# A change to a kernel

A Trainium2 kernel in raw Bass. Each change is traced through the code before it is run; then its result is given, and at the end why.

## The inputs

From the reference program:

~~~python
D_MODEL = 1024
BATCH = 1
SEQ = 512
DEPTH = 2
N_A_LAYERS = DEPTH // 2
N_B_LAYERS = DEPTH - N_A_LAYERS
CONV_WIDTH = 2 * D_MODEL
CONV_KERNEL = 31
N_HEADS = 16
QK_NOPE_DIM = 128
QK_ROPE_DIM = 64
V_HEAD_DIM = 128
KV_LORA_RANK = D_MODEL // 4
Q_LORA_RANK = D_MODEL // 2
ROPE_THETA = 10000.0
Q_BLOCK = 128
LN_EPS = 1e-5
RMS_EPS = 1e-6
MASK_VALUE = -1e30
kernel_name = "yoco_conformer_conv_mla_deepnorm"
_drawn_inputs = setup_inputs
def setup_inputs(seed: int = 0) -> dict:
    key = jax.random.key(seed)
    ks = jax.random.split(key, 20)
    f32 = jnp.float32
    beta = (8.0 * DEPTH) ** -0.25
    E = CONV_WIDTH
    HV = N_HEADS * V_HEAD_DIM
    def dense(k, shape, fan_in, scale=1.0):
        return jax.random.normal(k, shape, f32) * (scale * fan_in ** -0.5)
    def gain(k, shape):
        return 1.0 + 0.02 * jax.random.normal(k, shape, f32)
    def small(k, shape):
        return 0.02 * jax.random.normal(k, shape, f32)
    return {
        "x": jax.random.normal(ks[0], (BATCH, SEQ, D_MODEL), f32),
        "positions": jnp.broadcast_to(jnp.arange(SEQ, dtype=jnp.int32), (BATCH, SEQ)),
        "ln_g": gain(ks[1], (DEPTH, D_MODEL)),
        "ln_b": small(ks[2], (DEPTH, D_MODEL)),
        "a_w_in": dense(ks[3], (N_A_LAYERS, D_MODEL, 3 * E), D_MODEL),
        "a_b_in": small(ks[4], (N_A_LAYERS, 3 * E)),
        "a_conv_w": dense(ks[5], (N_A_LAYERS, CONV_KERNEL, E), CONV_KERNEL),
        "a_conv_b": small(ks[6], (N_A_LAYERS, E)),
        "a_norm_g": gain(ks[7], (N_A_LAYERS, E)),
        "a_norm_b": small(ks[8], (N_A_LAYERS, E)),
        "a_w_out": dense(ks[9], (N_A_LAYERS, E, D_MODEL), E, beta),
        "a_b_out": small(ks[10], (N_A_LAYERS, D_MODEL)),
        "kv_w_down": dense(ks[11], (D_MODEL, KV_LORA_RANK + QK_ROPE_DIM), D_MODEL),
        "kv_norm_g": gain(ks[12], (KV_LORA_RANK,)),
        "kv_w_uk": dense(ks[13], (KV_LORA_RANK, N_HEADS, QK_NOPE_DIM), KV_LORA_RANK),
        "kv_w_uv": dense(ks[14], (KV_LORA_RANK, N_HEADS, V_HEAD_DIM), KV_LORA_RANK),
        "b_w_in": dense(ks[15], (N_B_LAYERS, D_MODEL, Q_LORA_RANK + HV), D_MODEL),
        "b_q_norm_g": gain(ks[16], (N_B_LAYERS, Q_LORA_RANK)),
        "b_w_uq": dense(ks[17], (N_B_LAYERS, Q_LORA_RANK, N_HEADS, QK_NOPE_DIM + QK_ROPE_DIM), Q_LORA_RANK),
        "b_w_out": dense(ks[18], (N_B_LAYERS, HV, D_MODEL), HV, beta),
    }
def setup_inputs(seed=0):
    import zlib
    import numpy as np
    out = dict(_drawn_inputs(seed))
    spreads = {}
    factors = {'a_b_in': 8.0,
     'a_conv_b': 8.0,
     'a_norm_g': 8.0,
     'a_norm_b': 8.0,
     'a_b_out': 4.085,
     'kv_norm_g': 8.0,
     'b_q_norm_g': 8.0}
    for name, (base, spread) in spreads.items():
        noise = np.random.default_rng([zlib.crc32(name.encode()), seed]).standard_normal(out[name].shape)
        drawn = base * np.exp(spread * noise) if base else spread * noise
        out[name] = __import__('jax').numpy.asarray(drawn.astype(out[name].dtype))
    for name, factor in factors.items():
        out[name] = (out[name] * factor).astype(out[name].dtype)
    return out
~~~

## The kernel

This version passes the check below. Parts that the changes do not touch are left out, as marked.

~~~python
from contextlib import ExitStack
import numpy as np
import concourse.bass as bass
from concourse import mybir
F32 = mybir.dt.float32
F32R = mybir.dt.float32r
I32 = mybir.dt.int32
ALU = mybir.AluOpType
ACT = mybir.ActivationFunctionType
P = 128
BANK = 512
DEPTH = 2
D_MODEL = 1024
SEQ = 512
CONV_WIDTH = 2 * D_MODEL
TAPS = 31
PAD = TAPS - 1
N_HEADS = 16
NOPE = 128
ROPE = 64
V_DIM = 128
# ... lines 22 to 31 left out
CT = CONV_WIDTH // P
RT = SEQ // P
KQ = Q_RANK // P
KV = KV_RANK // P
# ... lines 36 to 41 left out
Z0 = 2 * CT
OUT0 = Z0 + CT
LAT0 = OUT0 + CT
LATENTS = KV + 1 + KQ
# ... lines 46 to 49 left out
SLOTS = 4
# ... lines 51 to 56 left out
BUNDLE_PARTS = ((UV, UK), (UK, BUNDLE))
V_BIN = 0
V_CONVB = V_BIN + 3 * CT
V_NG = V_CONVB + CT
V_NB = V_NG + CT
V_KVG = V_NB + CT
V_QG = V_KVG + KV
V_ALL = V_QG + KQ
# ... lines 65 to 70 left out
def wait(eng, semaphore, value):
    if not isinstance(value, int) or value > 0:
        eng.wait_ge(semaphore, value)
def trunk_kernel(nc, x, positions, ln_g, ln_b, a_w_in, a_b_in, a_conv_w, a_conv_b, a_norm_g,
# ... lines 75 to 86 left out
    with ExitStack() as ctx:
        def sem(name):
            return ctx.enter_context(nc.semaphore(name))
# ... lines 90 to 95 left out
        def at(name, base, offset_words, shape, dtype=F32):
            return nc.alloc_sbuf_tensor_at(name, shape, dtype, offset=base + 4 * offset_words)
# ... lines 98 to 102 left out
        TILE = SEQ
        reg_x = region(8 * TILE)
        reg_xt = region(16 * TILE)
        reg_u = region(CT * (SEQ + PAD))
# ... lines 107 to 110 left out
        ident = own("ident", [P, P])
        ones = own("ones", [P, P])
        conv_w = own("conv_w", [P, CT * TAPS])
        conv_w_hi = own("conv_w_hi", [P, CT * TAPS], F32R)
        conv_w_lo = own("conv_w_lo", [P, CT * TAPS], F32R)
        vec = own("vec", [P, V_ALL])
# ... lines 117 to 131 left out
        w_raw = [at(f"w_raw{i}", reg_w, i * CHUNK, [P, CHUNK]) for i in range(RAW_SLOTS)]
        w_hi = [at(f"w_hi{i}", reg_w, (RAW_SLOTS + i) * CHUNK, [P, CHUNK], F32R) for i in range(SLOTS)]
        w_lo = [at(f"w_lo{i}", reg_w, (RAW_SLOTS + SLOTS + i) * CHUNK, [P, CHUNK], F32R)
                for i in range(SLOTS)]
# ... lines 136 to 148 stand in the diff
        pos = at("pos", reg_acc, 6 * TILE, [P, SEQ])
        angle = at("angle", reg_acc, 7 * TILE, [P, SEQ])
        turns = at("turns", reg_acc, 8 * TILE, [P, SEQ])
        angle_c = at("angle_c", reg_acc, 9 * TILE, [P, SEQ])
        acc = at("acc", reg_acc, 0, [P, CT, SEQ])
        diag_hi = at("diag_hi", reg_z, 0, [P, TAPS, P], F32R)
        diag_lo = at("diag_lo", reg_z, TAPS * P, [P, TAPS, P], F32R)
        z_a = at("z_a", reg_z, 0, [P, CT, SEQ])
        g_hi = at("g_hi", reg_u, 0, [P, CT, SEQ], F32R)
        g_lo = at("g_lo", reg_z, 0, [P, CT, SEQ], F32R)
        csum = at("csum", reg_e, 0, [P, SEQ])
        vsum = at("vsum", reg_e, TILE, [P, SEQ])
        vsum_odd = at("vsum_odd", reg_e, 2 * TILE, [P, SEQ])
# ... lines 162 to 215 left out
        pt_lo = at("pt_lo", reg_x, 4 * TILE, [P, RT, SEQ], F32R)
        fg_hi = at("fg_hi", reg_u, 0, [P, N_HEADS, SEQ], F32R)
        fg_lo = at("fg_lo", reg_z, 0, [P, N_HEADS, SEQ], F32R)
        bank = [ctx.enter_context(nc.psum_tensor(f"bank{i}", [P, BANK], F32)) for i in range(8)]
        x_landed = [sem(f"x_landed{r}") for r in range(RT)]
        small_landed = sem("small_landed")
        w_landed = [sem(f"w_landed{i}") for i in range(RAW_SLOTS)]
        w_hi_ready, w_lo_ready, w_used = sem("w_hi_ready"), sem("w_lo_ready"), sem("w_used")
        ident_ready, consts_ready = sem("ident_ready"), sem("consts_ready")
        vec_turned, taps_turned, vec_ready = sem("vec_turned"), sem("taps_turned"), sem("vec_ready")
        taps_hi_ready, taps_lo_ready, taps_ready = sem("taps_hi_ready"), sem("taps_lo_ready"), sem("taps_ready")
        x_turned, xt_hi_ready, xt_lo_ready = sem("x_turned"), sem("xt_hi_ready"), sem("xt_lo_ready")
        table_step, angles_ready, rope_ready = sem("table_step"), sem("angles_ready"), sem("rope_ready")
        evacuated = sem("evacuated")
# ... lines 230 to 240 stand in the diff
        scaled, silu_done, gated, g_hi_ready, g_lo_ready = (
            sem("scaled"), sem("silu_done"), sem("gated"), sem("g_hi_ready"), sem("g_lo_ready"))
        res_landed, res_scaled, res_ready = sem("res_landed"), sem("res_scaled"), sem("res_ready")
        y_done, y_step, var_row_ready, rstd_row_ready, rstd_step, row_ready = (
            sem("y_done"), sem("y_step"), sem("var_row_ready"), sem("rstd_row_ready"),
            sem("rstd_step"), sem("row_ready"))
        h_turned, ht_copied, ht_hi_ready, ht_lo_ready, ht_lo_pool = (
            sem("h_turned"), sem("ht_copied"), sem("ht_hi_ready"), sem("ht_lo_ready"), sem("ht_lo_pool"))
        b_step, b_sum_done, b_var_ready, b_std_ready, b_rstd_ready = (
            sem("b_step"), sem("b_sum_done"), sem("b_var_ready"),
            sem("b_std_ready"), sem("b_rstd_ready"))
        lat_scaled, lat_hi_ready, lat_lo_ready = sem("lat_scaled"), sem("lat_hi_ready"), sem("lat_lo_ready")
        k_swapped = sem("k_swapped")
        bundle_landed, bundle_hi_ready, bundle_lo_ready = (
            sem("bundle_landed"), sem("bundle_hi_ready"), sem("bundle_lo_ready"))
        proj_done, proj_hi_ready, proj_lo_ready = sem("proj_done"), sem("proj_hi_ready"), sem("proj_lo_ready")
        qr_kept, q_swapped, rope_step, qr_rotated, qr_hi_ready, qr_split, qr_lo_ready = (
            sem("qr_kept"), sem("q_swapped"), sem("rope_step"), sem("qr_rotated"), sem("qr_hi_ready"),
            sem("qr_split"), sem("qr_lo_ready"))
        scores_done, masked, neg_top_ready, exp_done, inv_ready, prob_ready = (
            sem("scores_done"), sem("masked"), sem("neg_top_ready"), sem("exp_done"),
            sem("inv_ready"), sem("prob_ready"))
        prob_turned, pt_hi_ready, pt_lo_ready, pv_done, gate_ready = (
            sem("prob_turned"), sem("pt_hi_ready"), sem("pt_lo_ready"), sem("pv_done"), sem("gate_ready"))
# ... lines 265 to 281 stand in the diff
            extra = 16 if isinstance(c, int) and c >= ROPE_CHUNK and (c - ROPE_CHUNK) % RAW_SLOTS == 0 else 0
            return 16 * (c // RAW_SLOTS + 1) + extra
# ... lines 284 to 294 stand in the diff
                for s in range(1, ROUND + 1):
                    step(g, s)
            for s in range(1, ROUND):
                step(ROUNDS - 1, s)
        block = ctx.enter_context(nc.Block())
        @block.sync
        def _(sp):
            def raw_free(c):
                wait(sp, w_hi_ready, c - RAW_SLOTS + 1)
                wait(sp, w_lo_ready, c - RAW_SLOTS + 1)
            def load_columns(slot, source, column):
                sp.dma_start(w_raw[slot][:].rearrange("p (k m) -> p k m", m=P),
                             source[:, :, bass.ds(column, P)]).then_inc(w_landed[slot], 16)
# ... lines 308 to 426 left out
        def _(pool):
# ... lines 428 to 438 left out
            nc.gpsimd.memset(u[:, :, 0:PAD], 0.0).then_inc(pad_ready, 1)
            def split_lo(c, raw, slot):
                pool.wait_ge(w_hi_ready, c + 1)
                wait(pool, w_used, c - SLOTS + 1)
                nc.gpsimd.tensor_tensor(w_lo[slot][:], w_raw[raw][:], w_hi[slot][:].bitcast(F32),
                                        ALU.subtract).then_inc(w_lo_ready, 1)
            def glu(t, slot):
                pool.wait_ge(evacuated, 2 * t + 2)
                nc.gpsimd.tensor_tensor(u[:, bass.ds(t, 1), PAD:].rearrange("p o n -> p (o n)"), val[slot][:], sig[slot][:],
                                        ALU.mult).then_inc(u_ready, 1)
            def value_gate(t):
                for w in range(2):
# ... lines 451 to 460 stand in the diff
                t, k = shared_taps[n]
                if k == 0:
                    return
                pool.wait_ge(product_ready, n + 1)
# ... lines 465 to 503 stand in the diff
                pool.wait_ge(var_row_ready, n + 1)
                nc.gpsimd.tensor_scalar(rstd_row[:, r, 0:1], mean_var[:, r, 1:2], LN_EPS, None, ALU.add
                                        ).then_inc(rstd_step, 1)
                pool.wait_ge(rstd_step, n + 1)
                nc.gpsimd.tensor_tensor(rstd_row[:, r, 1:2], rstd_row[:, r, 0:1], minus_half[:, 0:1], ALU.pow
# ... lines 509 to 515 stand in the diff
                    nc.gpsimd.tensor_tensor(res[:, r, :], res[:, r, :], ln_rows[:, 2, :], ALU.add
                                            ).then_inc(res_ready, 1)
            def turned_lo(q):
                r, half = q // 2, q % 2
# ... lines 520 to 522 left out
                nc.gpsimd.tensor_tensor(ht_lo[cut], ht_copy[:, q, :].rearrange("p (k n) -> p k n", k=4),
                                        ht_hi[cut].bitcast(F32), ALU.subtract).then_inc(ht_lo_pool, 1)
            def split_bundle_lo(p, slot, part):
                lo, hi = BUNDLE_PARTS[part]
                pool.wait_ge(bundle_hi_ready, 2 * p + part + 1)
                nc.gpsimd.tensor_tensor(bundle_lo[slot][part][:], bundle_raw[:, lo:hi],
# ... lines 529 to 566 left out
        def _(act):
            def split_hi(c, raw, slot, landed):
                act.wait_ge(w_landed[raw], landed)
                wait(act, w_used, c - SLOTS + 1)
                nc.scalar.activation(w_hi[slot][:], w_raw[raw][:], ACT.Copy).then_inc(w_hi_ready, 1)
            def keep_value_gate(t, s):
                wait(act, u_ready, t - 1)
                act.wait_ge(w_used, 2 * t + 1)
                nc.scalar.activation(val[s % 2][:], bank[2 * s % 4][:], ACT.Identity,
                                     bias=vec[:, bass.ds(V_BIN + t, 1)]).then_inc(evacuated, 1)
                act.wait_ge(w_used, 2 * t + 2)
                nc.scalar.activation(sig[s % 2][:], bank[(2 * s + 1) % 4][:], ACT.Sigmoid,
                                     bias=vec[:, bass.ds(V_BIN + CT + t, 1)]).then_inc(evacuated, 1)
            def value_gate(t):
                if t > 0:
# ... lines 582 to 591 stand in the diff
                t, k = shared_taps[n]
                tap = conv_w[:, t * TAPS + k:t * TAPS + k + 1]
                if k == 0:
                    act.wait_ge(u_ready, t + 1)
                    nc.scalar.activation(acc[:, t, :], u[:, t, 0:SEQ], ACT.Identity, scale=tap,
                                         bias=vec[:, V_CONVB + t:V_CONVB + t + 1]).then_inc(product_ready, 1)
                else:
# ... lines 599 to 618 stand in the diff
                nc.scalar.activation(xt_hi[:, 4 * half:4 * half + 4, r * P:(r + 1) * P],
                                     bank[q % 4][:].rearrange("p (k n) -> p k n", k=4), ACT.Copy
                                     ).then_inc(xt_hi_ready, 1)
                if q % 4 == 3:
                    split_hi(q // 4, q // 4, q // 4, 16)
            act.wait_ge(taps_turned, 1)
            nc.scalar.activation(conv_w_hi[:], bank[4][:, 0:CT * TAPS], ACT.Copy).then_inc(taps_hi_ready, 1)
            act.wait_ge(vec_turned, 1)
            nc.scalar.activation(vec[:], bank[5][:, 0:V_ALL], ACT.Copy).then_inc(vec_ready, 1)
# ... lines 628 to 640 left out
            def keep_z(i):
                act.wait_ge(w_used, Z0 + i + 1)
                nc.scalar.activation(z_a[:, i, :], bank[i % 4][:], ACT.Silu,
                                     bias=vec[:, V_BIN + 2 * CT + i:V_BIN + 2 * CT + i + 1]
                                     ).then_inc(evacuated, 1)
            def z_split(i):
                c = Z0 + i
# ... lines 648 to 655 stand in the diff
                nc.scalar.activation(inner[:], inner[:], ACT.Silu,
                                     bias=vec[:, V_NB + t:V_NB + t + 1], scale=vec[:, V_NG + t:V_NG + t + 1]
                                     ).then_inc(silu_done, 1)
# ... lines 659 to 694 stand in the diff
                    branch_silu(t)
                if t >= 1:
                    branch_hi(t - 1)
            for k in range(SLOTS, CT):
                output_split(k)
                if 5 <= k < 5 + RT:
                    r = k - 5
                    act.wait_ge(res_landed, 64)
                    nc.scalar.activation(res[:, r, :], res[:, r, :], ACT.Copy, scale=ALPHA
# ... lines 704 to 725 left out
            def split_bundle_hi(p, slot, part):
                lo, hi = BUNDLE_PARTS[part]
# ... lines 728 to 741 left out
            for n in range(SLOTS, LATENTS + N_HEADS):
# ... lines 743 to 759 left out
                part = n - (LATENTS + N_HEADS - 3)
# ... lines 761 to 825 left out
            for n in range(CT):
                c = FIN0 + n
                split_hi(c, c % 2, c % SLOTS, landed_value(c))
                for k in range(2 * n, min(2 * n + 2, CT)):
                    act.wait_ge(gate_ready, k + 1)
                    if k >= KQ + KQ + KV + KV:
                        act.wait_ge(scores_done, RT * N_HEADS)
# ... lines 833 to 839 stand in the diff
                cut = (slice(None), slice(4 * half, 4 * half + 4), slice(r * P, (r + 1) * P))
                nc.vector.tensor_tensor(xt_lo[cut], bank[q % 4][:].rearrange("p (k n) -> p k n", k=4),
                                        xt_hi[cut].bitcast(F32), ALU.subtract).then_inc(xt_lo_ready, 1)
            steps = [0]
# ... lines 844 to 850 left out
            chained(nc.vector.tensor_scalar(turns[:], angle[:], 1.0 / TWO_PI, ROUNDER, ALU.mult, ALU.add))
            chained(nc.vector.tensor_scalar(turns[:], turns[:], -ROUNDER, None, ALU.add))
            for part in (PI_A, PI_B, PI_C):
                chained(nc.vector.scalar_tensor_tensor(out=angle[:], in0=turns[:], scalar=-part, in1=angle[:],
                                                       op0=ALU.mult, op1=ALU.add))
            chained(nc.vector.tensor_scalar(angle_c[:], angle[:], 0.5 * np.pi, None, ALU.add))
            chained(nc.vector.tensor_scalar(turns[:], angle_c[:], PI_SAFE, -TWO_PI, ALU.is_gt, ALU.mult))
            chained(nc.vector.tensor_tensor(angle_c[:], angle_c[:], turns[:], ALU.add))
            chained(nc.vector.tensor_scalar(angle_c[:], angle_c[:], PI_SAFE, -PI_SAFE, ALU.min, ALU.max))
            chained(nc.vector.tensor_scalar(angle[:], angle[:], PI_SAFE, -PI_SAFE, ALU.min, ALU.max))
            nc.vector.tensor_scalar(angle[:], angle[:], freq[:, 1:2], None, ALU.mult).then_inc(angles_ready, 1)
            dve.wait_ge(taps_hi_ready, 1)
            nc.vector.tensor_copy(conv_w[:], bank[4][:, 0:CT * TAPS]).then_inc(taps_ready, 1)
            nc.vector.tensor_tensor(conv_w_lo[:], bank[4][:, 0:CT * TAPS], conv_w_hi[:].bitcast(F32),
# ... lines 865 to 870 stand in the diff
                    nc.vector.tensor_copy(bank[SUM_BANK][:], acc[:, t, :]).then_inc(csum_done, 1)
                else:
                    nc.vector.tensor_tensor(bank[SUM_BANK][:] if n < CT - 1 else csum[:], bank[SUM_BANK][:],
                                            acc[:, t, :], ALU.add).then_inc(csum_done, 1)
            def one_tap(t, k, slot, before):
                column = t * TAPS + k
                if k == 0:
                    dve.wait_ge(u_ready, t + 1)
                    if t >= 5:
                        dve.wait_ge(rope_ready, 2)
                    nc.vector.tensor_scalar(bank[CONV_BANK[slot]][:], u[:, t, 0:SEQ], conv_w[:, column:column + 1],
                                            vec[:, V_CONVB + t:V_CONVB + t + 1], ALU.mult, ALU.add
                                            ).then_inc(tap_done, 1)
                else:
                    dve.wait_ge(tap_done, before)
                    nc.vector.scalar_tensor_tensor(
                        out=bank[CONV_BANK[slot]][:] if k < TAPS - 1 else acc[:, t, :], in0=u[:, t, k:k + SEQ],
                        scalar=conv_w[:, column:column + 1], in1=bank[CONV_BANK[slot]][:],
                        op0=ALU.mult, op1=ALU.add).then_inc(tap_done, 1)
            def convolve():
                coming = list(VECTOR_TILES)
                running, taken, last_of = [None, None], [0, 0], [0, 0]
                whole, done, summed, slot = [], 0, 0, 0
                while coming or running != [None, None]:
                    if running[slot] is None and coming and (slot == 0 or done >= SECOND_BEGINS):
                        running[slot], taken[slot] = coming.pop(0), 0
                    if running[slot] is not None:
                        t = running[slot]
                        if taken[slot] == 0 and last_of[slot]:
                            dve.wait_ge(tap_done, last_of[slot])
                        one_tap(t, taken[slot], slot, last_of[slot])
                        taken[slot] += 1
                        done += 1
                        last_of[slot] = done
                        if taken[slot] == TAPS:
                            whole.append((t, done))
                            running[slot] = None
                    slot = 1 - slot
                    if whole and done >= whole[0][1] + 2:
                        t, at_tap = whole.pop(0)
# ... lines 911 to 925 stand in the diff
            dve.wait_ge(pad_ready, 1)
            convolve()
            dve.wait_ge(mean_done, 1)
            for t in range(CT + 2):
                if t < CT:
# ... lines 931 to 940 stand in the diff
                stat_count[0] += 1
                dve.wait_ge(stat_step, stat_count[0])
            def refined_rstd(var, std, t, rstd, ready):
# ... lines 944 to 946 left out
                stat(nc.vector.tensor_scalar(t, t, -0.5, 1.5, ALU.mult, ALU.add))
                nc.vector.tensor_tensor(rstd, rstd, t, ALU.mult).then_inc(ready, 1)
            dve.wait_ge(var_done, 1)
            nc.vector.tensor_scalar(var_cols[:], bank[7][:, 0:RT], 1.0 / CONV_WIDTH, LN_EPS, ALU.mult, ALU.add
                                    ).then_inc(var_ready, 1)
            def scale_branch(t):
                wait(dve, g_lo_ready, t - 2)
# ... lines 954 to 1052 left out
            for m in range(LATENTS):
                dve.wait_ge(lat_hi_ready, m + 1)
                hi, lo = ((ckv_hi[:, m, :], ckv_lo[:, m, :]) if m < KV else (kr_hi[:], kr_lo[:]) if m == KV
# ... lines 1056 to 1152 left out
        def _(pe):
            def product(out_ap, parts, start, stop):
                last = None
                for n, (s_hi, s_lo, m_hi, m_lo) in enumerate(parts):
                    for m, (a, b) in enumerate(((s_lo, m_hi), (s_hi, m_lo), (s_hi, m_hi))):
                        last = nc.tensor.matmul(out_ap, a, b, start=(start and n == 0 and m == 0),
                                                stop=(stop and n == len(parts) - 1 and m == 2))
                return last
            pe.wait_ge(ident_ready, 2)
            for r in range(RT):
                pe.wait_ge(x_landed[r], 16)
                for half in range(2):
                    q = 2 * r + half
                    wait(pe, xt_lo_ready, q - 3)
                    for k in range(4):
                        last = nc.tensor.transpose(bank[q % 4][:, k * P:(k + 1) * P],
                                                   x_in[:, r, (4 * half + k) * P:(4 * half + k + 1) * P], ident[:])
                    last.then_inc(x_turned, 1)
            def small_transposes():
                pe.wait_ge(small_landed, 16 * SMALL_DMAS)
                for t in range(CT):
                    last = nc.tensor.transpose(bank[4][:, t * TAPS:(t + 1) * TAPS],
                                               taps_raw[:, t * P:(t + 1) * P], ident[0:TAPS, 0:TAPS])
                last.then_inc(taps_turned, 1)
                nc.tensor.transpose(bank[5][:, 0:V_ALL], vec_raw[:], ident[0:V_ALL, 0:V_ALL]
                                    ).then_inc(vec_turned, 1)
            def columns(c, slot, out_bank, bank_free, hi, lo):
                pe.wait_ge(w_hi_ready, c + 1)
                pe.wait_ge(w_lo_ready, c + 1)
                wait(pe, evacuated, bank_free)
                parts = [(w_hi[slot][:, k * P:(k + 1) * P], w_lo[slot][:, k * P:(k + 1) * P],
                          hi[:, k, :], lo[:, k, :]) for k in range(KD)]
                product(bank[out_bank][:], parts, True, True).then_inc(w_used, 1)
            def value_gate(j):
                for s in range(ROUND):
                    for w in range(2):
                        c = 2 * ROUND * j + 2 * s + w
# ... lines 1190 to 1207 stand in the diff
            for i in range(CT):
                if i == MEAN_AT:
                    pe.wait_ge(consts_ready, 4)
                    pe.wait_ge(csum_done, CT)
                    nc.tensor.matmul(bank[7][:], ones[:], csum[:], start=True, stop=True).then_inc(mean_done, 1)
                if i == VAR_AT:
                    pe.wait_ge(vsum_done, CT // 2)
                    pe.wait_ge(vsum_odd_done, CT // 2)
                    for b in range(RT):
                        for n, part in enumerate((vsum, vsum_odd)):
                            last = nc.tensor.matmul(bank[7][:, b:b + 1], part[:, b * P:(b + 1) * P], ones[:, 0:1],
                                                    start=n == 0, stop=n == 1)
# ... lines 1220 to 1225 stand in the diff
            def output_projection(c0, hi, lo, ring, banks_free, after=None):
                def tile(n, k, r):
                    slot, half = (c0 + n) % SLOTS, n // PASS
                    cut = slice(r * P, (r + 1) * P)
                    cols = slice(k % 2 * BANK, (k % 2 + 1) * BANK)
                    return product(bank[RT * half + r][:],
                                   [(hi(k)[:, cut], lo(k)[:, cut], w_hi[slot][:, cols], w_lo[slot][:, cols])],
# ... lines 1233 to 1236 left out
                for n in range(CT - RESIDENT):
                    arrive(n)
                    for k in (2 * (n % PASS), 2 * (n % PASS) + 1):
                        if n < PASS:
                            pe.wait_ge(g_lo_ready, ring * CT + k + 1)
                        for r in range(RT):
                            if k == 0 and RT * (n // PASS) + r in banks_free:
                                pe.wait_ge(*banks_free[RT * (n // PASS) + r])
                            last = tile(n, k, r)
# ... lines 1246 to 1251 left out
                for r in range(RT):
                    for n in range(CT - RESIDENT, CT):
                        if r == 0:
                            arrive(n)
                        for k in (2 * (n % PASS), 2 * (n % PASS) + 1):
                            last = tile(n, k, r)
# ... lines 1258 to 1263 left out
            def turn_h(q):
                r, half = q // 2, q % 2
                pe.wait_ge(row_ready, 2 * r + 2)
                for k in range(4):
                    last = nc.tensor.transpose(bank[q][:, k * P:(k + 1) * P],
# ... lines 1269 to 1285 left out
            def latent(n, cut):
# ... lines 1287 to 1289 left out
                parts = [(w_hi[c % SLOTS][:, k * P:(k + 1) * P], w_lo[c % SLOTS][:, k * P:(k + 1) * P],
# ... lines 1291 to 1316 left out
            def project_pair(p, slot):
# ... lines 1318 to 1324 left out
                for half in range(2):
                    wait(pe, proj_lo_ready, 6 * p - 1 + half)
                    for t in range(2):
                        cut = slice((2 * half + t) * P, (2 * half + t + 1) * P)
                        last = product(bank[PROJ_BANK[1 + half]][:, t * 2 * V_DIM:(t + 1) * 2 * V_DIM],
# ... lines 1330 to 1365 left out
            def turn(h):
                for to_bank, group, normalised in turn_groups:
                    pe.wait_ge(prob_ready, RT * h + normalised)
                    for b, first in group:
                        for k in range(b + 1):
                            last = nc.tensor.transpose(bank[to_bank][:, first + k * P:first + (k + 1) * P],
# ... lines 1372 to 1374 left out
            def attend(h, e, slot):
# ... lines 1376 to 1378 left out
                for k in range(RT):
                    last = product(bank[4][:, k * P:], [(v_hi[slot][:, k, cols], v_lo[slot][:, k, cols],
# ... lines 1381 to 1432 left out
~~~

## The check

Each version is built for the chip and then run in the instruction-level simulator with its race detector on. The run must end, and the outputs must be finite and agree with the reference within bounds. A version can fail by a data race, a semaphore race, a deadlock, NaN or inf, wrong values, a read of memory that it has not written, or a refusal by the build. The simulator fills memory that was never written with NaN and refuses most reads of bytes that still belong to an earlier tile. The race detector takes semaphore waits and drains, with what follows from them, as order. Queue order serves between TensorE's matmuls and transposes, except in the row-tile case below; on another engine it does not order a compute instruction's write after an earlier compute instruction's read, whatever the distance. It also counts as data races, when nothing orders them, two engines on one PSUM bank and 32-partition quadrant, reads included; two matmuls from different row tiles of one tiling mode into one bank and quadrant; and two Pool instructions in which different Q7 cores both read or both write the same 16 partitions, the cores being counted from each operand's start partition. A wait on an engine's compute instruction covers its earlier compute instructions. Most reads of SBUF or PSUM bytes last written under another tensor's name are refused, padding included.

## Change 1, to the kernel above

~~~diff
--- before.py
+++ after.py
@@ -136,13 +136,13 @@
         x_in = at("x_in", reg_x, 0, [P, RT, D_MODEL])
         val = [at(f"val{i}", reg_x, i * TILE, [P, SEQ]) for i in range(2)]
         sig = [at(f"sig{i}", reg_x, (2 + i) * TILE, [P, SEQ]) for i in range(2)]
-        cu_hi = at("cu_hi", reg_x, 4 * TILE, [P, SEQ + PAD], F32R)
-        cu_lo = at("cu_lo", reg_x, 4 * TILE + 544, [P, SEQ + PAD], F32R)
+        cu_hi = [at(f"cu_hi{i}", reg_x, 4 * TILE + 544 * i, [P, SEQ + PAD], F32R) for i in range(2)]
         sq = [at(f"sq{i}", reg_x, place * TILE, [P, SEQ]) for i, place in enumerate((0, 1, 4, 5))]
         rstd_diag = at("rstd_diag", reg_x, 2 * TILE, [P, SEQ])
         xt_hi = at("xt_hi", reg_xt, 0, [P, KD, SEQ], F32R)
         xt_lo = at("xt_lo", reg_xt, KD * SEQ, [P, KD, SEQ], F32R)
         u = at("u", reg_u, 0, [P, CT, SEQ + PAD])
+        u_lo = at("u_lo", reg_u, 0, [P, CT, SEQ + PAD], F32R)
         taps_raw = at("taps_raw", reg_acc, 0, [TAPS, CONV_WIDTH])
         vec_raw = at("vec_raw", reg_acc, 4 * TILE, [V_ALL, P])
         pos_int = at("pos_int", reg_acc, 5 * TILE, [P, SEQ], I32)
@@ -230,11 +230,11 @@
         u_ready, pad_ready = sem("u_ready"), sem("pad_ready")
         diag_hi_ready, diag_lo_ready = sem("diag_hi_ready"), sem("diag_lo_ready")
         cu_hi_ready, cu_lo_ready = sem("cu_hi_ready"), sem("cu_lo_ready")
-        pe_conv_done, pe_conv_kept = sem("pe_conv_done"), sem("pe_conv_kept")
+        diag_used, pe_conv_done, pe_conv_kept = sem("diag_used"), sem("pe_conv_done"), sem("pe_conv_kept")
         product_ready, product_added = sem("product_ready"), sem("product_added")
-        tap_done, csum_done, sums_cleared = sem("tap_done"), sem("csum_done"), sem("sums_cleared")
-        mean_done, centered, squared, vsum_done, vsum_odd_done, var_done = (
-            sem("mean_done"), sem("centered"), sem("squared"), sem("vsum_done"), sem("vsum_odd_done"),
+        tap_done, csum_done = sem("tap_done"), sem("csum_done")
+        mean_done, centered, squared_even, squared_odd, vsum_done, vsum_odd_done, var_done = (
+            sem("mean_done"), sem("centered"), sem("squared_even"), sem("squared_odd"), sem("vsum_done"), sem("vsum_odd_done"),
             sem("var_done"))
         var_ready, rstd_cols_ready, rstd_diag_ready, rstd_spread, stat_step = (
             sem("var_ready"), sem("rstd_cols_ready"), sem("rstd_diag_ready"), sem("rstd_spread"), sem("stat_step"))
@@ -265,17 +265,21 @@
         ln_rows_landed = sem("ln_rows_landed")
         stored = sem("stored")
         SMALL_DMAS = 9
-        MATRIX_TILE = 13
+        MATRIX_TILES = (12, 13)
+        MATRIX_BANK = (6, 3)
+        TAP_GROUPS = tuple(range(8 * g, min(8 * g + 8, TAPS)) for g in range(4))
         SHARED_TILES = (3, 9)
-        VECTOR_TILES = tuple(t for t in range(CT) if t != MATRIX_TILE and t not in SHARED_TILES)
+        VECTOR_TILES = tuple(t for t in range(CT) if t not in MATRIX_TILES and t not in SHARED_TILES)
         shared_taps = [(t, k) for t in SHARED_TILES for k in range(TAPS)]
-        PAIR_SHARE, MATRIX_SHARE, Z_SHARE = 3, 11, 2
+        PAIR_SHARE, MATRIX_SHARE, Z_SHARE = 3, 20, 2
         def added_before(n):
             return sum(1 for _, k in shared_taps[:n] if k > 0)
         SHARES_BEGIN = SHARED_TILES[0] + 2
-        MEAN_AT, VAR_AT, SPREAD_AT = 12, 15, CT
+        MEAN_AT, VAR_AT, SPREAD_AT = 11, 14, 15
+        SQUARES = {14: range(0, 4), 15: range(4, 9), OUT0 - Z0: range(9, CT)}
         GATE_BANK = (4, 5, 6)
         RSTD_BANK = 7
+        VSUM_BANK = 6
         PROJ_BANK = (7, 5, 6, 7, 5, 5, 6)
         SQUARE_STEPS = (2 * KV - 1, 2 * KV - 1 + 2 * KQ - 1)
         def landed_value(c):
@@ -284,11 +288,12 @@
         def pair_taps(t):
             n = max(0, t - SHARES_BEGIN)
             return range(PAIR_SHARE * n, PAIR_SHARE * (n + 1)) if t >= SHARES_BEGIN else range(0)
-        def matrix_taps():
+        def matrix_taps(g):
             first = PAIR_SHARE * (CT - SHARES_BEGIN)
-            return range(first, first + MATRIX_SHARE)
+            part = MATRIX_SHARE // len(TAP_GROUPS)
+            return range(first + part * g, first + part * (g + 1))
         def z_taps(i):
-            first = matrix_taps().stop + Z_SHARE * i
+            first = matrix_taps(len(TAP_GROUPS) - 1).stop + Z_SHARE * i
             return range(min(first, len(shared_taps)), min(first + Z_SHARE, len(shared_taps)))
         def heads_loop(eng, step):
             with eng.Fori(0, ROUNDS - 1) as g:
@@ -451,10 +456,10 @@
                     split_lo(2 * t + w, w, (2 * t + w) % SLOTS)
                 if t > 0:
                     glu(t - 1, (t - 1) % 2)
-                if t in (2, 3):
-                    conv_matrices(t - 2)
-                if t == MATRIX_TILE + 2:
-                    conv_input_lo()
+                if 2 <= t < 2 + len(TAP_GROUPS):
+                    conv_matrices(0, t - 2)
+                if t - 2 in MATRIX_TILES:
+                    conv_input_lo(MATRIX_TILES.index(t - 2))
                 for n in pair_taps(t):
                     add_product(n)
             def add_product(n):
@@ -465,39 +470,45 @@
                 wait(pool, product_added, added_before(n))
                 nc.gpsimd.tensor_tensor(acc[:, t, :], acc[:, t, :], tap_product[n % 2][:], ALU.add
                                         ).then_inc(product_added, 1)
-            def conv_matrices(part):
-                lo, hi = (0, TAPS // 2) if part == 0 else (TAPS // 2, TAPS)
+            def conv_matrices(m, g):
+                lo, hi = TAP_GROUPS[g][0], TAP_GROUPS[g][-1] + 1
                 n = hi - lo
-                pool.wait_ge(taps_hi_ready, 1)
-                taps = conv_w_hi[:, MATRIX_TILE * TAPS + lo:MATRIX_TILE * TAPS + hi].bitcast(F32)
+                if m == 0:
+                    pool.wait_ge(taps_hi_ready, 1)
+                else:
+                    pool.wait_ge(diag_used, g + 1)
+                taps = conv_w_hi[:, MATRIX_TILES[m] * TAPS + lo:MATRIX_TILES[m] * TAPS + hi].bitcast(F32)
                 nc.gpsimd.tensor_tensor(diag_hi[:, lo:hi, :],
                                         ident[:].unsqueeze(1).broadcast_to([P, n, P]),
                                         taps.unsqueeze(2).broadcast_to([P, n, P]),
                                         ALU.mult).then_inc(diag_hi_ready, 1)
-            def conv_input_lo():
-                pool.wait_ge(cu_hi_ready, 1)
-                nc.gpsimd.tensor_tensor(cu_lo[:], u[:, MATRIX_TILE, :],
-                                        cu_hi[:].bitcast(F32), ALU.subtract).then_inc(cu_lo_ready, 1)
+            def conv_input_lo(m):
+                pool.wait_ge(cu_hi_ready, m + 1)
+                nc.gpsimd.tensor_tensor(u_lo[:, MATRIX_TILES[m], :], u[:, MATRIX_TILES[m], :],
+                                        cu_hi[m][:].bitcast(F32), ALU.subtract).then_inc(cu_lo_ready, 1)
             for t in range(CT):
                 value_gate(t)
             def add_odd_square(t):
-                pool.wait_ge(squared, t + 1)
-                if t == 1:
-                    nc.gpsimd.tensor_copy(vsum_odd[:], sq[t % 4][:]).then_inc(vsum_odd_done, 1)
-                else:
-                    pool.wait_ge(vsum_odd_done, t // 2)
-                    nc.gpsimd.tensor_tensor(vsum_odd[:], vsum_odd[:], sq[t % 4][:], ALU.add
-                                            ).then_inc(vsum_odd_done, 1)
+                pool.wait_ge(squared_odd, t // 2)
+                pool.wait_ge(vsum_odd_done, t // 2)
+                nc.gpsimd.tensor_tensor(vsum_odd[:], vsum_odd[:], sq[t % 4][:], ALU.add).then_inc(vsum_odd_done, 1)
+            def add_odd_squares(tiles):
+                for t in tiles:
+                    if t % 2 == 1 and t > 1:
+                        add_odd_square(t)
             for i in range(CT):
                 split_lo(Z0 + i, i % 2, i % SLOTS)
                 if i == 0:
                     glu(CT - 1, (CT - 1) % 2)
-                    for n in matrix_taps():
-                        add_product(n)
+                    for g in range(len(TAP_GROUPS)):
+                        conv_matrices(1, g)
+                        for n in matrix_taps(g):
+                            add_product(n)
                 for n in z_taps(i):
                     add_product(n)
-            for t in range(1, CT, 2):
-                add_odd_square(t)
+                add_odd_squares(SQUARES.get(i, ()))
+            split_lo(OUT0, OUT0 % 2, OUT0 % SLOTS)
+            add_odd_squares(SQUARES[CT])
             pool.wait_ge(var_ready, 1)
             nc.gpsimd.tensor_tensor(rstd_cols[:], var_cols[:], minus_half[:], ALU.pow).then_inc(rstd_cols_ready, 1)
             def rstd_of_row(n, r):
@@ -509,7 +520,8 @@
                                         ).then_inc(rstd_row_ready, 1)
             for k in range(CT):
                 c = OUT0 + k
-                split_lo(c, c % 2, c % SLOTS)
+                if k > 0:
+                    split_lo(c, c % 2, c % SLOTS)
                 if 6 <= k < 6 + RT:
                     r = k - 6
                     pool.wait_ge(res_scaled, r + 1)
@@ -582,10 +594,10 @@
                     for w in range(2):
                         split_hi(2 * t + w, w, (2 * t + w) % SLOTS, 16 * (t + 1))
                     keep_value_gate(t - 1, (t - 1) % ROUND)
-                if 2 <= t < 6:
-                    conv_matrices(range(8 * (t - 2), min(8 * (t - 1), TAPS)))
-                if t == MATRIX_TILE + 2:
-                    conv_input_hi()
+                if 2 <= t < 2 + len(TAP_GROUPS):
+                    conv_matrices(0, t - 2)
+                if t - 2 in MATRIX_TILES:
+                    conv_input_hi(MATRIX_TILES.index(t - 2))
                 for n in pair_taps(t):
                     tap_times_u(n)
             def tap_times_u(n):
@@ -599,20 +611,22 @@
                     wait(act, product_added, added_before(n - 1))
                     nc.scalar.activation(tap_product[n % 2][:], u[:, t, k:k + SEQ], ACT.Copy, scale=tap
                                          ).then_inc(product_ready, 1)
-            def conv_matrices(taps):
-                for k in taps:
+            def conv_matrices(m, g):
+                if m == 1:
+                    act.wait_ge(diag_used, g + 1)
+                for k in TAP_GROUPS[g]:
+                    column = MATRIX_TILES[m] * TAPS + k
                     nc.scalar.activation(
-                        diag_lo[:, k, :], ident[:], ACT.Copy,
-                        scale=conv_w_lo[:, MATRIX_TILE * TAPS + k:MATRIX_TILE * TAPS + k + 1].bitcast(F32)
+                        diag_lo[:, k, :], ident[:], ACT.Copy, scale=conv_w_lo[:, column:column + 1].bitcast(F32)
                     ).then_inc(diag_lo_ready, 1)
-            def conv_input_hi():
-                act.wait_ge(u_ready, MATRIX_TILE + 1)
-                nc.scalar.activation(cu_hi[:], u[:, MATRIX_TILE, :], ACT.Copy).then_inc(cu_hi_ready, 1)
-            def keep_conv():
-                act.wait_ge(pe_conv_done, 1)
-                nc.scalar.activation(acc[:, MATRIX_TILE, :], bank[6][:], ACT.Identity,
-                                     bias=vec[:, V_CONVB + MATRIX_TILE:V_CONVB + MATRIX_TILE + 1]
-                                     ).then_inc(pe_conv_kept, 1)
+            def conv_input_hi(m):
+                act.wait_ge(u_ready, MATRIX_TILES[m] + 1)
+                nc.scalar.activation(cu_hi[m][:], u[:, MATRIX_TILES[m], :], ACT.Copy).then_inc(cu_hi_ready, 1)
+            def keep_conv(m):
+                t = MATRIX_TILES[m]
+                act.wait_ge(*((diag_used, len(TAP_GROUPS)), (pe_conv_done, 1))[m])
+                nc.scalar.activation(acc[:, t, :], bank[MATRIX_BANK[m]][:], ACT.Identity,
+                                     bias=vec[:, V_CONVB + t:V_CONVB + t + 1]).then_inc(pe_conv_kept, 1)
             for q in range(2 * RT):
                 r, half = q // 2, q % 2
                 act.wait_ge(x_turned, q + 1)
@@ -648,8 +662,13 @@
                 split_hi(c, c % 2, c % SLOTS, landed_value(c))
             def square(t):
                 act.wait_ge(centered, t + 1)
-                wait(act, (vsum_done, vsum_odd_done)[t % 2], t // 2 - 1)
-                nc.scalar.activation(sq[t % 4][:], acc[:, t, :], ACT.Square).then_inc(squared, 1)
+                if t < 2:
+                    nc.scalar.activation((bank[VSUM_BANK], vsum_odd)[t][:], acc[:, t, :], ACT.Square
+                                         ).then_inc((vsum_done, vsum_odd_done)[t], 1)
+                else:
+                    wait(act, (vsum_done, vsum_odd_done)[t % 2], t // 2 - 1)
+                    nc.scalar.activation(sq[t % 4][:], acc[:, t, :], ACT.Square
+                                         ).then_inc((squared_even, squared_odd)[t % 2], 1)
             def branch_silu(t):
                 act.wait_ge(scaled, t + 1)
                 inner = bank[GATE_BANK[t % 3]]
@@ -659,36 +678,40 @@
             def branch_hi(k):
                 act.wait_ge(gated, k + 1)
                 nc.scalar.activation(g_hi[:, k, :], bank[GATE_BANK[k % 3]][:], ACT.Copy).then_inc(g_hi_ready, 1)
+            def output_split(k):
+                c = OUT0 + k
+                split_hi(c, c % 2, c % SLOTS, landed_value(c))
             for i in range(CT):
                 z_split(i)
                 if i == 0:
                     keep_value_gate(CT - 1, (CT - 1) % ROUND)
-                    for n in matrix_taps():
-                        tap_times_u(n)
-                if i == 3:
-                    keep_conv()
-                if i == CT - 1:
-                    for t in range(10):
-                        square(t)
+                    for g in range(len(TAP_GROUPS)):
+                        conv_matrices(1, g)
+                        for n in matrix_taps(g):
+                            tap_times_u(n)
+                    keep_conv(0)
+                if i == 2:
+                    keep_conv(1)
+                for t in SQUARES.get(i, ()):
+                    square(t)
                 if i >= 3:
                     keep_z(i - 3)
                 for n in z_taps(i):
                     tap_times_u(n)
-            for t in range(10, CT):
+            output_split(0)
+            for t in SQUARES[CT]:
                 square(t)
-            def output_split(k):
-                c = OUT0 + k
-                split_hi(c, c % 2, c % SLOTS, landed_value(c))
-            for k in range(2):
-                output_split(k)
-                keep_z(CT - 3 + k)
+            keep_z(CT - 3)
+            output_split(1)
             act.wait_ge(rstd_cols_ready, 1)
             for b in range(RT):
                 nc.scalar.activation(rstd_diag[:, b * P:(b + 1) * P], ident[:], ACT.Copy,
                                      scale=rstd_cols[:, b:b + 1]).then_inc(rstd_diag_ready, 1)
-            keep_z(CT - 1)
+            keep_z(CT - 2)
             output_split(2)
             for t in range(CT + 1):
+                if t == 3:
+                    keep_z(CT - 1)
                 if t == 9:
                     output_split(3)
                 if t < CT:
@@ -833,7 +856,6 @@
                     nc.scalar.activation(fg_hi[:, k, :], gate[:, k, :], ACT.Copy).then_inc(g_hi_ready, 1)
         @block.vector
         def _(dve):
-            nc.vector.memset(vsum[:], 0.0).then_inc(sums_cleared, 1)
             for q in range(2 * RT):
                 r, half = q // 2, q % 2
                 dve.wait_ge(xt_hi_ready, q + 1)
@@ -865,6 +887,7 @@
                                     ALU.subtract).then_inc(taps_lo_ready, 1)
             CONV_BANK, SUM_BANK = (4, 5), 7
             SECOND_BEGINS = 14
+            OTHERS_AT = TAPS * len(VECTOR_TILES) - 12
             def add_to_csum(t, n):
                 wait(dve, csum_done, n)
                 if n == 0:
@@ -911,15 +934,16 @@
                         dve.wait_ge(tap_done, at_tap)
                         add_to_csum(t, summed)
                         summed += 1
-                dve.wait_ge(pe_conv_kept, 1)
-                add_to_csum(MATRIX_TILE, summed)
-                dve.wait_ge(product_added, added_before(len(shared_taps)))
-                for n, t in enumerate(SHARED_TILES):
-                    add_to_csum(t, summed + 1 + n)
+                    if done == OTHERS_AT:
+                        dve.wait_ge(pe_conv_kept, len(MATRIX_TILES))
+                        dve.wait_ge(product_added, added_before(len(shared_taps)))
+                        for t in MATRIX_TILES + SHARED_TILES:
+                            add_to_csum(t, summed)
+                            summed += 1
                 dve.wait_ge(tap_done, done)
-                for n, (t, _) in enumerate(whole):
-                    add_to_csum(t, summed + 1 + len(SHARED_TILES) + n)
-            dve.wait_ge(sums_cleared, 1)
+                for t, _ in whole:
+                    add_to_csum(t, summed)
+                    summed += 1
             dve.wait_ge(vec_ready, 1)
             dve.wait_ge(taps_ready, 1)
             dve.wait_ge(taps_lo_ready, 1)
@@ -931,10 +955,11 @@
                     nc.vector.scalar_tensor_tensor(out=acc[:, t, :], in0=bank[7][:], scalar=-1.0 / CONV_WIDTH,
                                                    in1=acc[:, t, :], op0=ALU.mult, op1=ALU.add
                                                    ).then_inc(centered, 1)
-                if t >= 2 and t % 2 == 0:
-                    dve.wait_ge(squared, t - 1)
-                    wait(dve, vsum_done, t // 2 - 1)
-                    nc.vector.tensor_tensor(vsum[:], vsum[:], sq[(t - 2) % 4][:], ALU.add).then_inc(vsum_done, 1)
+                if t >= 4 and t % 2 == 0:
+                    dve.wait_ge(squared_even, t // 2 - 1)
+                    dve.wait_ge(vsum_done, t // 2 - 1)
+                    nc.vector.tensor_tensor(bank[VSUM_BANK][:] if t < CT else vsum[:], bank[VSUM_BANK][:],
+                                            sq[(t - 2) % 4][:], ALU.add).then_inc(vsum_done, 1)
             stat_count = [0]
             def stat(instruction):
                 instruction.then_inc(stat_step, 1)
@@ -1190,18 +1215,25 @@
                         columns(c, (2 * s + w) % SLOTS, (2 * s + w) % 4, c - 3, xt_hi, xt_lo)
                         if isinstance(c, int) and c == 0:
                             small_transposes()
-            def convolve():
-                pe.wait_ge(diag_hi_ready, 2)
-                pe.wait_ge(diag_lo_ready, TAPS)
-                pe.wait_ge(cu_lo_ready, 1)
-                parts = [(diag_hi[:, k, :], diag_lo[:, k, :], cu_hi[:, k:k + SEQ], cu_lo[:, k:k + SEQ])
-                         for k in range(TAPS)]
-                product(bank[6][:], parts, True, True).then_inc(pe_conv_done, 1)
+            def convolve(m):
+                pe.wait_ge(cu_lo_ready, m + 1)
+                wait(pe, evacuated, 2 * CT if m == 1 else 0)
+                for g, taps in enumerate(TAP_GROUPS):
+                    pe.wait_ge(diag_hi_ready, len(TAP_GROUPS) * m + g + 1)
+                    pe.wait_ge(diag_lo_ready, TAPS * m + taps[-1] + 1)
+                    parts = [(diag_hi[:, k, :], diag_lo[:, k, :], cu_hi[m][:, k:k + SEQ],
+                              u_lo[:, MATRIX_TILES[m], k:k + SEQ]) for k in taps]
+                    last = product(bank[MATRIX_BANK[m]][:], parts, g == 0, g == len(TAP_GROUPS) - 1)
+                    if m == 0:
+                        last.then_inc(diag_used, 1)
+                if m == 1:
+                    last.then_inc(pe_conv_done, 1)
             pe.wait_ge(xt_lo_ready, 2 * RT)
             value_gate(0)
             with pe.Fori(1, ROUNDS) as j:
                 value_gate(j)
-            convolve()
+            for m in range(len(MATRIX_TILES)):
+                convolve(m)
             def spread_rstd():
                 pe.wait_ge(rstd_diag_ready, RT)
                 nc.tensor.matmul(bank[7][:], ones[:], rstd_diag[:], start=True, stop=True).then_inc(rstd_spread, 1)
@@ -1220,6 +1252,8 @@
                     last.then_inc(var_done, 1)
                 if i == SPREAD_AT:
                     spread_rstd()
+                if i == 3:
+                    pe.wait_ge(pe_conv_kept, len(MATRIX_TILES))
                 columns(Z0 + i, i % SLOTS, i % 4, Z0 + i - 3, xt_hi, xt_lo)
             if SPREAD_AT == CT:
                 spread_rstd()
~~~

### Trace

1. The diff, hunk by hunk.
 - Buffers: `cu_hi` becomes two buffers in reg_x. `cu_lo` goes; `u_lo` (F32R) is laid over `u` in reg_u.
 - Semaphores: `diag_used`, `squared_even` and `squared_odd` are added; `sums_cleared` and `squared` go.
 - Constants: matrix tiles 12 and 13 in banks 6 and 3, four tap groups, MATRIX_SHARE 20, MEAN_AT 11, VAR_AT 14, SPREAD_AT 15, VSUM_BANK 6, `SQUARES`.
 - Pool: `conv_matrices(m, g)`, `conv_input_lo(m)`, odd squares moved into the z loop, `split_lo(OUT0)` moved earlier.
 - ACT: `conv_matrices(m, g)`, `conv_input_hi(m)`, `keep_conv(m)`, squares spread out, `keep_z` of the last tiles moved.
 - DVE: the vsum memset is removed; `OTHERS_AT` puts the four other tiles' csum adds inside the while loop; even squares accumulate in bank 6.
 - PE: `convolve(m)` by groups, plus a `pe_conv_kept` wait at z column 3.

2. `u_lo` over `u`: is anything read under the wrong name? Pool writes `u_lo[:, 12, :]`, all 542 words, from `u[:, 12, :]` after `pool.wait_ge(cu_hi_ready, m + 1)`, so ACT's read of u[12] is over. Afterwards only PE reads those bytes, under `u_lo`. `one_tap` visits VECTOR_TILES, which omits 12 and 13; the shared taps read tiles 3 and 9. The write is element for element in place. Closed by the `cu_hi_ready` wait.

3. `cu_hi`: words 2048..2590 and 2592..3134 of reg_x. `sq[2]` and `sq[3]` lie over them at 2048..3072. The first such square follows `centered`, which follows `mean_done`, `csum_done` and DVE's `pe_conv_kept` wait of 2; that in turn follows `pe_conv_done`. Closed by that chain.

4. Matrices for m=1: Pool waits `diag_used` g+1 before overwriting group g of `diag_hi`, and ACT does so for `diag_lo`. PE's last matmul of each m=0 group raises `diag_used`, and matmuls complete in program order. PE then waits `diag_hi_ready` 5..8 and `diag_lo_ready` 39, 47, 55, 62; these match 4 plus 4 instructions and 31 plus 31. Each count comes from one engine. Closed.

5. Bank 3: `wait(pe, evacuated, 2 * CT if m == 1 else 0)` waits 32, which ACT reaches at `keep_value_gate(15)` with i=0, before its `conv_matrices(1, g)`. `keep_conv(1)` runs at i=2, and PE's column 3, the next writer of bank 3, waits `pe_conv_kept` 2. Is there a cycle? ACT at z_split(2) needs `w_used` 31, and PE gave 32 before convolving. Pool's i=0 work needs `evacuated` 32 and `diag_used` 1..4, all of which come without it. No cycle.

6. Bank 6: ACT's `keep_conv(0)` waits `diag_used` 4, so m=0 is whole. Square(0) overwrites bank 6 only after `centered` 1, which lies behind DVE's `pe_conv_kept` wait. `z_a` over the diag region starts at `keep_z(0)`, i=3, after `keep_conv(1)`. Closed.

7. Shared taps: pairs 0..32, matrix 33..52 in fives, z 53..61. The total is 62, matching two tiles of 31.

8. DVE's `convolve`, by hand. VECTOR_TILES has 16-2-2 = 12 tiles, 372 taps, so OTHERS_AT = 360. The loop alternates slots, and `slot == 0 or done >= SECOND_BEGINS` lets slot 1 start at done=14. Slot 0's tap k (k >= 15) gives done = 14 + 2(k-14); slot 1's tap j gives done = 13 + 2j while both run. Each slot takes six tiles, 186 taps: slot 1's sixth pop, the twelfth overall, comes at its 156th tap, before slot 0 finishes. Slot 0 finishes its last tile at done = 14 + 2*172 = 358, when slot 1 has 172 taps and 14 to go.

9. The tail. `coming` is empty, so slot 0 is idle, yet its trips still pass through the loop.
 - Slot 1: done=359. Slot 0: idle, done=359.
 - Slot 1: done=360. `done >= whole[0][1] + 2` is 360 >= 358+2, so the eleventh vector tile is added as n=10. Then `if done == OTHERS_AT:` is true, and tiles 12, 13, 3, 9 go in as n=11..14.
 - Slot 0: idle, done still 360. Is `if done == OTHERS_AT:` guarded by a tap having been issued? It stands at the level of `slot = 1 - slot`, outside `if running[slot] is not None:`. It is true a second time.
 - The loop goes on, since slot 1 still has 12 taps; its next trip gives 361.
 The block is therefore emitted twice, the second time with n=15..18.

10. Effect. `bank[SUM_BANK][:] if n < CT - 1 else csum[:]` makes n=15, 16, 17 and 18 each write csum as the bank plus one tile. The bank, finished at n=14, holds 15 tiles. The last vector tile, added after the loop, is n=19 and writes csum as the bank plus that tile, which happens to be the right total. So csum is written five times, `csum_done` ends at 20, and only the last write is right.

11. The reader. PE at i=11: `pe.wait_ge(csum_done, CT)`, i.e. 16, then `nc.tensor.matmul(bank[7][:], ones[:], csum[:], ...)`. Count 16 comes with n=15, the first duplicate. The writes at n=16..19 come later on DVE, whose only waits there are on `csum_done` and `tap_done`, its own semaphores; `dve.wait_ge(mean_done, 1)` stands after `convolve()`. Could another PE wait cover n=19? The neighbours wait on `consts_ready`, `w_hi_ready`, `w_lo_ready`, `evacuated` and `pe_conv_kept`, raised by ACT or Pool on the printed paths, and nothing printed makes those depend on the later csum adds. So PE's read of csum is unordered with four DVE writes. The matmul also writes bank 7 while DVE still reads it as SUM_BANK at n=16..19: a PSUM bank and quadrant conflict, which the Trainium skill's PSUM page says the hardware reports as a collision rather than arbitrating.

12. Remaining places. vsum: square(0) writes bank 6 and raises `vsum_done` to 1. DVE adds tiles 2..14 at t=4..16 with waits `squared_even` 1..7 and `vsum_done` 1..7. At t=16 the sum goes to `vsum`, giving `vsum_done` 8 = CT//2. The odd side is likewise 1 + 7 = 8. The vsum memset is no longer needed. ACT's squares 0..3 at i=14 need `centered` 1..4, and PE at column 14 needs `vsum_done` 8, hence all squares, the last of which come after `output_split(0)`. That split needs `w_used` 45, and PE has given 46 before column 14. `keep_z(12)`, tile 12's evacuation, comes after the squares; PE's column 14 needs only `evacuated` 43, reached by `keep_z(10)` at i=13. No cycle.

13. Weighing. The convolution hand-offs and square counts close. The double entry at done=360 is fixed when the kernel is written out and does not depend on the schedule: eight extra-tile adds against the four intended, with PE released at 16 of 20. It should be met as a data race on csum and bank 7 around the mean matmul. A wrong mean is possible as well, but depends on timing, so it ranks second. The forecast is a data race.

Verdict before the run: it fails with a data race (chance of passing: 4 in 100).

### Result

The version failed with a data race.

~~~text
RaceCondition: Single-core race (core 0)
READ(csum_109) without proper synchronization with prior op WRITE(csum_109) which is DVE instruction #400, but this READ is only synchronized with DVE instructions through #399.
Prior Instruction I-3457 : DVE TensorTensor wait:S[csum_done]>=16 out=[dt.float32@csum_109_set:[[512, 128], [1, 512]]] in=[dt.float32@bank7_set:[[512, 128], [1, 512]], dt.float32@acc_103_set+6656:[[8192, 128], [1, 512]]] op=AluOpType.add  update:S[csum_done]++1
Current Instruction I-5434 :  PE Matmult wait:S[csum_done]>=16 out=[dt.float32@bank7_set:[[512, 128], [1, 512]]] in=[dt.float32@csum_109_set:[[512, 128], [1, 512]], dt.float32@ones_50_set:[[128, 128], [1, 128]]] start_tensor_calc=True stop_tensor_calc=True tile_size=(128, 128) tile_position=(0, 0)  update:S[mean_done]++1
~~~

## Trying a fix

Steps 9 to 11 found this fault. The prior DVE write, waiting for `csum_done` 16, is n=16: `acc_103_set+6656` is tile 13, repeated. PE also waits for 16, which n=15 supplies. A repair can emit the `OTHERS_AT` block once; `summed`, 11 then 15, separates its two visits.

~~~diff
--- before.py
+++ after.py
@@ -935,5 +935,5 @@
                         add_to_csum(t, summed)
                         summed += 1
-                    if done == OTHERS_AT:
+                    if done == OTHERS_AT and summed < len(VECTOR_TILES):
                         dve.wait_ge(pe_conv_kept, len(MATRIX_TILES))
                         dve.wait_ge(product_added, added_before(len(shared_taps)))
~~~

At done=360 the eleventh vector add leaves `summed` at 11, below 12, so the four tiles enter as n=11 to 14. The idle trip sees 15 and skips. The last tile becomes n=15, the sole csum write, and raises `csum_done` to exactly 16 after every read of bank 7. The main risk is a fault behind it in the square sums, the reused bank 6 or the left-out output waits; the printed counts there close, so passing is likely. Chance of passing: 87 in 100.

The patched version passed the check.

The run confirms that with `summed < len(VECTOR_TILES)` added no race is left under the check; the patched version was not run on a chip. The patch cures the fault, adds no wait and gives up nothing of the change: the four tiles still enter inside the loop. The forecast's "after every read of bank 7" is too wide: DVE reads that bank again when centring, after `mean_done`. The reads that precede count 16 are those of the running sum.

## Why change 1 failed

The deciding rule is that a semaphore value covers instructions only up to the one that raised it. The message applies it: the read is ordered with DVE only through the instruction before the prior write.

Before the change the shared and matrix tiles were added after the `while` loop, so no idle trip could repeat them. There were CT adds in all, and the last was the one that raised the count for which PE waits.

A chip would be harmed too, depending on timing: count 16 releases both engines, so `csum` may change under the matmul, and the matmul writes bank 7 while DVE reads it, which the Trainium skill's PSUM page calls a collision with wrong data.

The trace in hindsight. The forecast was right, and steps 8 to 11 decided it.

Step 12 is false where it says "`keep_z(12)`, tile 12's evacuation, comes after the squares". It runs at i=15, after squares 0..8 but before `output_split(0)` and squares 9..15; `keep_z(13)` is the one after the last squares. The conclusion of no cycle stands, since `keep_z(12)` needs `w_used` 45 and PE has given 46 before column 14, whose own `evacuated` 43 comes from `keep_z(10)`.

The bank 7 conflict and the possible wrong mean share this cause; the patched version has neither. The hand-offs closed in steps 2 to 7 are supported by its passing run, which keeps them.

To carry over. When work is moved into a generation loop behind an equality on a counter, check whether any trip leaves the counter unchanged, and count the semaphore increments emitted against the value the reader waits for.
